# A change to a kernel

A Trainium2 kernel in Tile. Each change is traced through the code before it is run; then its result is given, and at the end why.

## The inputs

From the reference program:

~~~python
D_MODEL = 1024
BATCH = 1
SEQ = 128
DEPTH = 2
DEC_BATCH = 1
DEC_SEQ = 256
PAST_LEN = 128
GRID_W = 64
HEAD_DIM = 64
MIX_W = D_MODEL
A_W = MIX_W // 4
B_W = MIX_W // 2
C_W = MIX_W // 4
A_HEADS = A_W // HEAD_DIM
B_HEADS = B_W // HEAD_DIM
B_KV = B_HEADS // 4
B_GROUP = B_HEADS // B_KV
C_HEADS = C_W // HEAD_DIM
LORA_W = 64
LORA_A = 64
LORA_G = 128
RW_W = 3 * A_W + LORA_W + LORA_A + LORA_G
AT_W = B_W + 2 * B_KV * HEAD_DIM
DN_W = 4 * C_W + 4 * C_HEADS
PROJ_W = RW_W + AT_W + DN_W
WINDOW = 128
BLOCK = 128
CHUNK = 64
CONV_K = 5
ROPE_BASE = 10000.0
ROT_HALF = HEAD_DIM // 2
ROT_PAIRS = ROT_HALF // 2
D_FF = 2816
N_MOD = 9
EPS = 1e-6
LNX_EPS = 64e-5
ATTN_SCALE = HEAD_DIM ** -0.5
NEG_INF = -1e30
kernel_name = 'hybrid_dit_rwkv7_swa_gdn_step'
~~~

The reference program's inputs, by name, type and shape:

~~~text
x_prompt: float32 [1, 128, 1024]
x_sample: float32 [1, 256, 1024]
cache_attn_k: float32 [1, 2, 128, 2, 64]
cache_attn_v: float32 [1, 2, 128, 2, 64]
state_rwkv: float32 [1, 2, 2, 4, 64, 64]
state_delta: float32 [1, 2, 2, 4, 64, 64]
c: float32 [1, 1024]
c_ctx: float32 [1024]
norm_w: float32 [2, 3, 1024]
ada_w: float32 [2, 1024, 9216]
ada_b: float32 [2, 9216]
ffn_w_in: float32 [2, 2, 1024, 5632]
ffn_w_out: float32 [2, 2, 2816, 1024]
w_in: float32 [2, 1024, 2832]
w_out: float32 [2, 1024, 1024]
rwkv_mu: float32 [2, 1024]
rwkv_w0: float32 [2, 2, 256]
rwkv_w2: float32 [2, 2, 64, 256]
rwkv_a0: float32 [2, 2, 256]
rwkv_a2: float32 [2, 2, 64, 256]
rwkv_g2: float32 [2, 128, 256]
rwkv_kk: float32 [2, 256]
rwkv_ka: float32 [2, 256]
rwkv_rk: float32 [2, 256]
rwkv_lnx_w: float32 [2, 256]
rwkv_lnx_b: float32 [2, 256]
attn_sink: float32 [2, 8]
dn_conv: float32 [2, 5, 768]
dn_A_log: float32 [2, 2, 4]
dn_dt_bias: float32 [2, 2, 4]
dn_norm_w: float32 [2, 64]
final_norm_w: float32 [1024]
~~~

## The kernel

This version passes the check below. Parts that the changes do not touch are left out, as marked.

~~~python
from contextlib import ExitStack, contextmanager
import heapq
import numpy as np
import concourse.bass as bass
import concourse.tile as tile
from concourse import mybir
from concourse._compat import with_exitstack
F32 = mybir.dt.float32
F32R = mybir.dt.float32r
BF16 = mybir.dt.bfloat16
I32 = mybir.dt.int32
AF = mybir.ActivationFunctionType
ALU = mybir.AluOpType
AX = mybir.AxisListType
P = 128
DM = 1024
KT = 8
# ... lines 18 to 20 left out
TOK = 384
# ... lines 22 to 32 left out
ROOM = {"kA": "h", "kS": "h", "vt": "h", "pt": "h", "ev": "h", "w0b": "h", "lora": "h", "yb": "r"}
TUNE = {'near': (-1.0, -1.0), 'ahead': 8000.0, 'ahead2': 8000.0, 'finish': 5000.0, 'clock': True, 'dummy': 53.5, 'd1': 3600.0, 'd2': 7000.0}
BIAS = {"ada02": -100000.0, "ada03": -100000.0, "ada04": -100000.0, "ada05": -100000.0, "ada06": -100000.0,
    "ada11": -100000.0, "ada12": -100000.0, "ada13": -100000.0, "ada14": -100000.0, "ada15": -100000.0,
    "ada16": -100000.0, "ada17": -100000.0, "ada18": -100000.0, "attn0.1": 500.0, "attn2.0": 3000.0,
    "attn2.1": 22600.0, "gates.0": 12700.0, "inv0.0": -16400.0, "inv0.1": -22600.0, "inv1.1": -9500.0,
# ... lines 39 to 45 stand in the diff
    c = {}
    c["ident"] = np.eye(P)
    c["sel16"] = u % 32 == np.arange(16)[None, :]
    c["ones_mean"] = np.full((P, P), 1.0 / DM)
    c["blk"] = (u // 64) == (t // 64)
    c["blkm"] = c["blk"] / 64.0
# ... lines 52 to 56 left out
    c["le"] = u <= t
# ... lines 58 to 62 left out
    pos = np.arange(256)
# ... lines 64 to 75 left out
_COFF = {}
_n = 0
for _k, _v in _C.items():
    _COFF[_k] = (_n, _v.shape[1])
    _n += _v.shape[1]
_CW = _n
_CKEEP = _COFF["aplace"][0]
# ... lines 83 to 103 left out
class View:
# ... lines 105 to 110 left out
    def rearrange(self, s, **kw):
        return self._step(lambda a: a.rearrange(s, **kw))
    def to_broadcast(self, shape):
        return self._step(lambda a: a.to_broadcast(shape))
    def partition_broadcast(self, n):
        return self._step(lambda a: a.partition_broadcast(n))
    def bitcast(self, dt):
        return self._step(lambda a: a.bitcast(dt))
# ... lines 119 to 138 left out
class Op:
    __slots__ = ("eng", "meth", "args", "kw", "cost", "lat", "preds", "succs", "bufs", "idx", "cp", "need", "ready",
                 "start", "end", "tset", "label", "group", "seed", "filler", "follows", "pos", "held", "stall", "dma", "alts", "done",
                 "name", "real", "parts", "seq", "lead", "mode", "out", "port")
class _Eng:
    def __init__(self, rec, name):
        self.rec, self.name = rec, name
    def __getattr__(self, meth):
# ... lines 147 to 152 stand in the diff
    AF.Ln: "natural_log_exp_and_others",
    AF.Exp: "natural_log_exp_and_others",
# ... lines 155 to 158 left out
class Recorder:
# ... lines 160 to 162 left out
        self.layer, self.label, self.group, self.seed, self.filler, self.after, self.lead = "", "", None, False, False, (), 0.0
# ... lines 164 to 175 left out
    def tile(self, tag, shape, dtype=F32, name=None):
        b = Buf(self, tag, shape, dtype, f"{name or tag}_{len(self.bufs)}")
        self.bufs.append(b)
        return b.view()
    @contextmanager
    def chain(self):
        self.parts = []
        yield
        parts, self.parts = self.parts, None
        self.add("tensor", "chain", (), {}, parts)
    def add(self, eng, meth, args, kw, parts=None):
# ... lines 187 to 197 left out
        for _, args, kw in op.parts:
# ... lines 199 to 249 left out
    def copy(self, out, in_, pool=True):
        c = [("scalar", "copy", dict(out=out, in_=in_)), ("vector", "tensor_copy", dict(out=out, in_=in_))]
        if pool and in_.buf.tag not in PSUM:
            c.append(("gpsimd", "tensor_copy", dict(out=out, in_=in_)))
        return self.any(*c)
    def scale(self, out, in_, s):
        return self.any(
            ("scalar", "activation", dict(out=out, in_=in_, func=AF.Copy, scale=s)),
            ("vector", "tensor_scalar", dict(out=out, in0=in_, scalar1=s, scalar2=None, op0=ALU.mult)),
        )
    def negate(self, out, in_):
        return self.any(
            ("scalar", "activation", dict(out=out, in_=in_, func=AF.Copy, scale=-1.0)),
            ("vector", "tensor_scalar", dict(out=out, in0=in_, scalar1=-1.0, scalar2=None, op0=ALU.mult)),
        )
    def tt(self, out, in0, in1, op):
        kw = dict(out=out, in0=in0, in1=in1, op=op)
        return self.any(("vector", "tensor_tensor", kw), ("gpsimd", "tensor_tensor", kw))
    def stt(self, **kw):
        return self.vector.scalar_tensor_tensor(**kw)
    def fill(self, out, v):
        return self.any(*[(e, "memset", dict(ap=out, constant=v)) for e in ("gpsimd", "vector")])
    def product(self, m, a, kw):
# ... lines 273 to 281 left out
        rows, wide = up(k), up(mm)
        if dt == F32R:
            rows = wide = P
# ... lines 285 to 296 left out
    def stream(self, t, seq, tiles, speed, mode=None):
        end = t
        for c, full, cells, _, shape, load in seq:
            if shape != mode:
                if mode is not None:
                    t = max([t] + tiles) + SWITCH + load
                mode = shape
# ... lines 304 to 309 left out
    def estimate(self, op):
        _, a, kw = op.parts[0] if op.eng == "tensor" else (0, op.args, op.kw)
# ... lines 312 to 314 left out
        ps = any(v.buf.tag in PSUM for v in views)
# ... lines 316 to 370 left out
    def order(self):
# ... lines 372 to 397 left out
        pos = 0.0
# ... lines 399 to 408 left out
        for tag, t in tags.items():
# ... lines 410 to 419 left out
            t.free, t.live, t.wait = [(0.0, i) for i in range(t.n)], set(), []
# ... lines 421 to 438 left out
        free = dict.fromkeys(engs, 0.0)
# ... lines 440 to 442 left out
        def enter(op):
            if op.lead > 0 or op.pos <= work + (self.ahead2 if op.follows else self.ahead):
# ... lines 445 to 447 left out
            else:
                heapq.heappush(gated, (op.pos - (self.ahead2 if op.follows else self.ahead), op.idx))
        def turn(e, kind, t):
            x = port["gpsimd" if e == "vector" else "vector"] if kind else (0.0, 0.0)
            if kind == 1:
# ... lines 453 to 459 stand in the diff
            if op.need == 0:
                enter(op)
        while len(out) < len(ops):
            progress = False
            for t in tags.values():
                if t.wait and t.free and (stuck or min(t.free)[0] <= now):
# ... lines 466 to 472 left out
            for e in engs:
# ... lines 474 to 479 left out
                while avail[e]:
# ... lines 481 to 493 left out
                    if not ok:
                        t.wait.append((*item, e))
# ... lines 496 to 534 left out
                if e == "tensor" and self.clock and self.dummy and past:
                    while now >= (win + 1) * TICK:
                        win, warm, busy, over = win + 1, busy >= COLS, over, 0.0
                    while past and past[0][0] < now - TICK:
                        dens -= past.pop(0)[1]
                    c = self.dummy if pick is None else ops[pick[1]].cost
                    left = dens + (0.0 if pick is None else ops[pick[1]].held)
                    for x in past:
                        if x[0] > now + c - TICK:
                            break
                        left -= x[1]
                    if left < (self.d2 if pick is None else self.d1):
                        if pick is not None:
                            heapq.heappush(avail[e], pick)
# ... lines 549 to 556 stand in the diff
                        heapq.heappush(wake, free[e])
                        progress = True
# ... lines 559 to 565 left out
                for b in op.bufs:
                    if b.slot is None:
                        t = tags[b.tag]
                        x = min(t.free)
                        t.free.remove(x)
# ... lines 571 to 577 left out
                if e == "tensor":
# ... lines 579 to 582 left out
                    mode = op.out
# ... lines 584 to 613 left out
                for b in op.bufs:
                    b.left -= 1
                    b.last = max(b.last, op.end + op.lat)
                    if b.left == 0:
# ... lines 618 to 620 left out
                        heapq.heappush(wake, b.last)
# ... lines 622 to 627 left out
            if not progress:
                while wake and wake[0] <= now:
# ... lines 630 to 632 left out
                    continue
                if not wake:
# ... lines 635 to 646 stand in the diff
            ps = self.pools[1].tile([P, 512], F32, name="idle_ps")[:]
# ... lines 648 to 654 stand in the diff
                    pool = self.pools[1] if b.tag in PSUM else self.pools[2] if b.tag.startswith("dram") else self.pools[0]
                    b.real = pool.tile(b.shape, b.dtype, tag=f"{b.tag}_{b.slot}", name=b.name)[:]
# ... lines 657 to 661 left out
            for meth, args, kw in op.parts if op.eng == "tensor" else [(op.meth, op.args, op.kw)]:
                ins = getattr(getattr(self.nc, op.eng), meth)(*[fix(x) for x in args], **{k: fix(x) for k, x in kw.items()})
                op.name.append(getattr(getattr(ins, "ins", ins), "name", None))
# ... lines 665 to 669 left out
def hybrid_step(ctx: ExitStack, tc: tile.TileContext, ins, outs, dbg=None, depth=DEPTH):
    dbg = dbg or {}
    I = ins
# ... lines 673 to 679 left out
    def u2(name, dt=F32):
        return ut(name, dt)[:, 0:2 * TOK].rearrange("p (t c) -> p t c", t=2)
    def tt(name, w=TOK, dt=F32):
        return nc.tile("t", [P, w], dt, name)
    def bank(name="ps"):
        return nc.tile("ps", [P, 512], F32, name)
    def small(name, shape, dt=F32):
        return nc.tile(name, shape, dt, name)
# ... lines 688 to 695 left out
    cst = small("cst", [P, _CKEEP])
# ... lines 697 to 702 left out
    def C(name):
        o, w = _COFF[name]
        return cst[:, o:o + w]
    ident = C("ident")
# ... lines 707 to 738 left out
        ps = bank("aps")
# ... lines 740 to 780 left out
        ps = bank("aps3")
# ... lines 782 to 806 left out
        sc = nc.tile("dram_ada", [4, 2, DM], F32, "adas")
# ... lines 808 to 813 left out
        ps = bank("aps2")
# ... lines 815 to 817 left out
    def scaled(l, n, k):
        x = cur.xs[k] = nc.tile("u", [P, 2 * NC2], F32R, "xs")
        hi, lo = x[:, 0:NC2], x[:, NC2:2 * NC2]
# ... lines 821 to 838 left out
        ps = bank("rps")
# ... lines 840 to 843 left out
    def split_w(raw, nk, w=P):
        hi = nc.tile("w", [P, KT, P], F32R, "whi")
        lo = nc.tile("w", [P, KT, P], F32R, "wlo")
        nc.scalar.copy(out=hi[:, 0:nk, 0:w], in_=raw[:, 0:nk, 0:w])
# ... lines 848 to 853 left out
    def mm3(ps, wc, k, a, n, first, last, m=P):
        hi, lo = wc
        ah, al = a[:, 0:n], a[:, n:2 * n]
        nc.tensor.matmul(ps, lhsT=hi[:, k, 0:m], rhs=ah, start=first, stop=False)
        nc.tensor.matmul(ps, lhsT=hi[:, k, 0:m], rhs=al, start=False, stop=False)
        nc.tensor.matmul(ps, lhsT=lo[:, k, 0:m], rhs=ah, start=False, stop=last)
    def normed(wc, ps, m=P):
# ... lines 861 to 870 left out
    def ffn(l, f, nxt, side):
# ... lines 872 to 875 left out
        for t in range(NH):
# ... lines 877 to 884 left out
            s4 = nc.tile("s4", [P, 4], F32, "s4")
# ... lines 886 to 909 left out
    def turned(k):
        if k == 0:
            cur.yt = [[ut("yt")[:, 0:512] for _ in range(3)] for _ in range(2)]
        xw = tt("xw")
        nc.scale(xw, xT[:, k, :], V("final_w", k))
        ps = bank("yps")
        for t in range(3):
            nc.tensor.transpose(ps[:, t * P:(t + 1) * P], xw[:, t * P:(t + 1) * P], ident)
        for t in range(3):
            nc.copy(cur.yt[k // 4][t][:, (k % 4) * P:(k % 4 + 1) * P], ps[:, t * P:(t + 1) * P])
    def nxt_norm(l, n):
        def f(k):
            if l < depth:
                scaled(l, n, k)
            else:
# ... lines 925 to 930 stand in the diff
        prj = [None] * 14
        def new_prj(i):
            x = ut("prj")
            for j in range(2):
                for a, b in ((0, 2), (130, 132), (388, 390)):
                    nc.fill(x[:, j * PADW + a:j * PADW + b], 0.0)
                prj[i + j] = x[:, j * PADW:(j + 1) * PADW]
        def evac(ps, dst):
            s4 = nc.tile("s4", [P, 4], F32, "s4")
            nc.scalar.copy(out=s4[:, 0:2], in_=ps[:, TOK:NC2])
            gt = tt("pg")
            nc.vector.tensor_tensor(out=gt, in0=ps[:, 0:TOK], in1=rstd, op=ALU.mult)
            for g, (a, b) in enumerate(GRP):
# ... lines 944 to 949 left out
        two = lambda x: [x[:, a:b] for a, b in GRP]
# ... lines 951 to 996 left out
        def unit(dst, src, scale_in, post):
# ... lines 998 to 1000 left out
            nc.tensor.matmul(ps[:, 0:TOK], lhsT=C("blk"), rhs=sq, start=True, stop=True)
            rin = tt("urin")
            nc.scalar.activation(out=rin, in_=ps[:, 0:TOK], func=AF.Ln, bias=eps_t)
            nc.scalar.activation(out=rin, in_=rin, func=AF.Exp, scale=-0.5)
            nc.stt(out=dst, in0=src, scalar=post, in1=rin, op0=ALU.mult, op1=ALU.mult)
        tok = [None] * 3
        def token_major(i, src):
            x = u2("tok").rearrange("p t c -> p (t c)")
            tok[i] = [x[:, b * 256:(b + 1) * 256] for b in range(3)]
            for b in range(3):
                ps = bank("tokp")
                for t in range(2):
                    nc.tensor.transpose(ps[:, t * P:(t + 1) * P], src[:, t, b * P:(b + 1) * P], ident)
                nc.copy(tok[i][b], ps[:, 0:256])
        bonus = u2("bonus")
# ... lines 1016 to 1022 stand in the diff
        def whole(s1, m):
            x = s1[4 * m:4 * m + 24].rearrange("(m c) x -> m (c x)", c=4)[:, 0:P * P]
            return x.rearrange("m (p q) -> p m q", p=P)
        def new_l(S, kind, d, name="L"):
            S.L[d][kind] = ut(name)[:, 0:768].rearrange("p (m c) -> p m c", m=6)
        def put_l(S, kind, d, t):
            if kind not in zs:
                zs[kind] = nc.tile("dram_s1", [96, 32 * P + 32], F32, "s1")
            nc.sync.dma_start(out=whole(zs[kind], (d * 2 + t) * 6), in_=S.L[d][kind])
        def rwkv_pre(t):
            nc.label = f"preR{t}"
            S = st[t]
# ... lines 1035 to 1040 left out
            S.mid = nc.tile("mid", [P, 2, 2, 3], F32, "mid")
            S.step = nc.tile("step", [P, 2], F32, "step")
            kds = []
            for d in range(2):
# ... lines 1045 to 1067 left out
                first, last = (0, 128) if d == 0 else (128, 0)
# ... lines 1069 to 1088 left out
            nc.tensor.matmul(ps[:, 0:TOK], lhsT=C("blk"), rhs=bq, start=True, stop=True)
            nc.vector.tensor_tensor(out=bonus[:, t, :], in0=ps[:, 0:TOK], in1=sh[4 + t], op=ALU.mult)
        def delta_pre(t):
# ... lines 1092 to 1096 left out
            S.gam = nc.tile("gam", [P, 2, 3], F32, "gam")
# ... lines 1098 to 1150 left out
        def stage_inv(kind):
# ... lines 1152 to 1162 left out
            for c in range(31, 0, -1):
                w = 32 - c
                p3 = pr[:, 0:c * w].rearrange("q (a b) -> q a b", a=c)
                nc.tt(p3, R[:, 0:c, c:c + 1].to_broadcast([112, c, w]), Z[:, c:c + 1, c:32].to_broadcast([112, c, w]), ALU.mult)
                nc.tt(Z[:, 0:c, c:32], Z[:, 0:c, c:32], p3, ALU.subtract)
            nc.copy(ZT, Z.rearrange("q r t -> q t r"))
            zc[kind] = [nc.tile("b", [P, 24, 32], F32, nm) for nm in ("Zc", "ZTc")]
            for src, dst, nm in zip((Z, ZT), zc[kind], ("dram_s2", "dram_s3")):
# ... lines 1171 to 1173 left out
                nc.sync.dma_start(out=dst, in_=s2.rearrange("m q t -> q m t"))
        def stage_lev(kind):
# ... lines 1176 to 1183 stand in the diff
                    M = slice((d * 2 + t) * 6, (d * 2 + t) * 6 + 6)
                    nc.sync.dma_start(out=L, in_=whole(zs[kind], M.start))
                    Zc, ZTc = (x[:, M, :] for x in zc[kind])
                    Y = S.Y[d][kind] = ut("Y")[:, 0:768].rearrange("p (m c) -> p m c", m=6)
                    A = tt("A").rearrange("p (m c) -> p m c", m=6)
                    nc.fill(Y, 0.0)
                    nc.fill(A, 0.0)
                    for c in range(4):
                        q = slice(32 * c, 32 * c + 32)
                        a = slice(32 * (c % 2), 32 * (c % 2) + 32)
# ... lines 1194 to 1245 stand in the diff
        s0 = small("s0", [P, 2, 2, 2, 64])
        nc.sync.dma_start(out=s0, in_=I["states"][l])
        srn = small("srn", [P, 2, 2, 64])
        def zero_bank(ps):
            ps.buf.free_order = True
# ... lines 1251 to 1389 stand in the diff
            nc.copy(x[:, 0:TOK], y, pool=False)
            nc.tt(x[:, TOK:2 * TOK], y, x[:, 0:TOK], ALU.subtract)
        def blk_mean(src):
            ps = bank("bm")
            nc.tensor.matmul(ps[:, 0:TOK], lhsT=C("blkm"), rhs=src, start=True, stop=True)
            return ps[:, 0:TOK]
        def rsq(ps, eps):
            rin = tt("rsq")
            nc.scalar.activation(out=rin, in_=ps, func=AF.Ln, bias=eps)
            nc.scalar.activation(out=rin, in_=rin, func=AF.Exp, scale=-0.5)
            return rin
        def out_rwkv(t, po):
# ... lines 1402 to 1424 left out
        vt = ut("vt")[:, 0:512].rearrange("p (b c) -> p b c", b=4)
# ... lines 1426 to 1445 left out
        def attn(b):
# ... lines 1447 to 1450 left out
            for kv in range(2):
# ... lines 1452 to 1454 left out
                step = 4 if b == 0 else 2
                for g0 in range(0, 4, step):
                    mxs = nc.tile("mxs", [P, 4, step], F32, "mxs")
# ... lines 1458 to 1491 left out
            for q in range(w // P):
                pts = []
                for pe in pes:
                    ps = bank("ptp")
                    for g in range(4):
                        nc.tensor.transpose(ps[:, blkc(g)], pe[g][:, blkc(q)], ident)
                    pts.append(ut("pt")[:, 0:512])
                    nc.copy(pts[-1], ps)
                with nc.chain():
                    for kv, pt in enumerate(pts):
                        nc.tensor.matmul(pv[half(kv), :], lhsT=vt[:, 0 if b == 0 else 1 + q, half(kv)], rhs=pt, start=(q == 0), stop=(q == w // P - 1))
            p3 = pv.rearrange("p (g c) -> p g c", g=4)
            for q in range(2):
                nc.scalar.copy(out=yb[q][:, :, blkc(b)], in_=p3[:, 2 * q:2 * q + 2, :])
        def scan(t, step, out, name):
# ... lines 1507 to 1514 stand in the diff
            rwkv_pre(t)
        stage_inv(0)
        nc.label = "prD"
        cop = [u2("co") for _ in range(3)]
# ... lines 1519 to 1539 left out
        ps = bank("pab")
# ... lines 1541 to 1551 left out
        ps = bank("abp")
        for b in range(3):
            nc.tensor.matmul(ps[:, b * 16:(b + 1) * 16], lhsT=abT[:, b * P:(b + 1) * P], rhs=C("sel16"), start=True, stop=True)
        ab = small("ab", [P, 3, 16])
# ... lines 1556 to 1562 stand in the diff
        nc.vector.scalar_tensor_tensor(out=z1, in0=z0, scalar=-1.0, in1=z0, op0=ALU.mult, op1=ALU.min)
        nc.scalar.activation(out=z1, in_=z1, func=AF.Exp)
        nc.vector.tensor_scalar(out=z2, in0=z1, scalar1=1.0, scalar2=None, op0=ALU.add)
        nc.vector.scalar_tensor_tensor(out=z3, in0=z2, scalar=-1.0, in1=z1, op0=ALU.add, op1=ALU.subtract)
        nc.vector.reciprocal(out=z4, in_=z2)
        nc.vector.tensor_tensor(out=z3, in0=z3, in1=z4, op=ALU.mult)
        nc.scalar.activation(out=z2, in_=z2, func=AF.Ln)
        nc.vector.scalar_tensor_tensor(out=z0, in0=z0, scalar=0.0, in1=z2, op0=ALU.max, op1=ALU.add)
        nc.vector.tensor_tensor(out=z0, in0=z0, in1=z3, op=ALU.subtract)
        gl = small("gl", [P, 3, 8])
        nc.vector.scalar_tensor_tensor(out=gl, in0=z0, scalar=-1.0, in1=nA[:, None, :].to_broadcast([P, 3, 8]), op0=ALU.mult, op1=ALU.mult)
        ps = bank("gcum")
        for q, nm in enumerate(("le", "ge", "gt", "lt")):
            nc.tensor.matmul(ps[:, q * 12:(q + 1) * 12], lhsT=C(nm), rhs=gl[:, :, (q % 2) * 4:(q % 2) * 4 + 4], start=True, stop=True)
        cg = small("cg", [P, 24])
        nc.copy(cg.rearrange("p (d h b) -> p d h b", d=2, h=4), ps[:, 0:24].rearrange("p (d b h) -> p d h b", d=2, b=3))
        eg = small("eg", [P, 4, 3, 4])
        nc.scalar.activation(out=eg.rearrange("p q b h -> p (q b h)"), in_=ps[:, 0:48], func=AF.Exp)
        neg = small("neg", [P, 2, 3, 4])
# ... lines 1582 to 1587 stand in the diff
        nc.negate(cr, ps[0:24, 0:P])
        cdr = nc.tile("dram_c", [24, P], F32, "cdr")
# ... lines 1590 to 1594 left out
        qn, kn = cop[0], cop[1]
        token_major(1, cop[2])
        token_major(2, kn)
        nc.label = "prA"
        aq = [u2("aq"), u2("aq")]
# ... lines 1600 to 1652 left out
    ps = bank("fps")
# ... lines 1654 to 1665 left out
_OUTS = [
    (1, 128, 1024), (1, 256, 1024), (DEPTH, 128, 128), (DEPTH, 128, 128), (DEPTH, 128, 2, 2, 64), (1, 2, 2, 4, 64, 64),
]
def _build(nc, arrays, dbg=None, **kw):
# ... lines 1670 to 1672 left out
    outs = [nc.dram_tensor(f"out_{i}", s, F32, kind="ExternalOutput").ap() for i, s in enumerate(_OUTS)]
# ... lines 1674 to 1677 left out
def _arrays(inputs):
    I = {n: np.asarray(a) for n, a in inputs.items()}
    cat = np.concatenate
    A = {}
    cst = np.zeros((P, _CW), np.float32)
# ... lines 1683 to 1688 left out
    cols = [I[n].reshape(-1, P) for n in ("norm_w", "ada_b", "final_norm_w", "rwkv_mu", "rwkv_a0")]
# ... lines 1690 to 1696 left out
    tiles = lambda w: w.reshape(*w.shape[:-2], w.shape[-2] // P, P, w.shape[-1] // P, P)
# ... lines 1698 to 1709 left out
    st = np.stack([I["state_rwkv"][0].swapaxes(-1, -2), I["state_delta"][0]], 1)
# ... lines 1711 to 1727 left out
~~~

## The check

Each version is built for the chip and then run in the instruction-level simulator with its race detector on. The run must end, and the outputs must be finite and agree with the reference within bounds. A version can fail by a data race, a semaphore race, a deadlock, NaN or inf, wrong values, a read of memory that it has not written, or a refusal by the build. The simulator fills memory that was never written with NaN and refuses most reads of bytes that still belong to an earlier tile. Tile gives a tile its slot at its first write; tiles of one tag take their slots in the order in which the code first writes them, while other ready work may be reordered; a deadlock over slots is found when the kernel is built.

## Change 1, to the kernel above

~~~diff
--- before.py
+++ after.py
@@ -39,7 +39,7 @@
     "lev0.0": -900.0, "lev1.0": 800.0, "lev1.1": -21400.0, "prA.1": -3000.0, "prD.0": -20100.0, "prD.1": 4700.0,
     "preD0.0": 7000.0, "preD1.0": 500.0, "preD1.1": 26600.0, "preR0.0": 5700.0, "preR1.1": -3200.0,
     "scD0.0": -24700.0, "scD0.1": -11900.0, "scD1.1": -3000.0, "scR0.1": -600.0, "scR1.1": -11300.0}
-PLACES = {"u": 30, "r": 3, "w": 6, "a": 3, "b": 2, "h": 5, "t": 10, "ps": 7, "mxs": 2, "dram_ada": 2, "dram_s1": 2, "dram_s2": 2, "dram_s3": 2, "s4": 6, "sqr": 4}
+PLACES = {"u": 30, "r": 3, "w": 6, "a": 3, "b": 2, "h": 5, "t": 10, "ps": 7, "mxs": 2, "dram_ada": 2, "dram_s1": 2, "dram_s2": 2, "dram_s3": 2, "s4": 6, "sqr": 2}
 def _consts():
     i = np.arange(P)
     u, t = i[:, None], i[None, :]
@@ -147,6 +147,12 @@
         return lambda *a, **k: self.rec.add(self.name, meth, a, k)
 TICK, COLS = 10240 / 3, 3060.0
 SWITCH = 95.0
+_HALF = (slice(0, 64), slice(64, P))
+IDLE = {
+    (P, 64): [(slice(0, P), c, 0) for c in _HALF],
+    (64, P): [(r, slice(0, P), q) for q, r in enumerate(_HALF)],
+    (64, 64): [(r, c, q) for q, r in enumerate(_HALF) for c in _HALF],
+}
 _OUT = ("out", "ap", "accum_out")
 PSUM = ("ps",)
 TSETS = {
@@ -453,7 +459,7 @@
                 return max(t, x[1])
             return max(t, x[0], x[1] if kind == 3 else 0.0)
         win, busy, over, warm, ndum, past, dens, colt = 0, 0.0, 0.0, False, 0, [], 0.0, [0.0] * 16
-        mode, nsw = (P, P), 0
+        mode, nsw, idle = (P, P), 0, []
         bus, tset, now, out, emit, wake, stuck = 0.0, None, 0.0, [], [], [], False
         port = {"vector": [0.0, 0.0], "gpsimd": [0.0, 0.0]}
         for op in ops:
@@ -549,8 +555,13 @@
                         c = self.dummy * (1 if warm else 2)
                         ndum += 1
                         emit.append(None)
-                        free[e] = max([now] + colt) + c + (SWITCH + 12.0 if mode != (P, P) else 0.0)
-                        colt, mode = [free[e]] * 16, (P, P)
+                        if mode in IDLE:
+                            free[e] = max([now] + colt) + c + 13.0 * (len(IDLE[mode]) - 1)
+                        else:
+                            free[e] = max([now] + colt) + c + (SWITCH + 12.0 if mode != (P, P) else 0.0)
+                            mode = (P, P)
+                        idle.append(mode)
+                        colt = [free[e]] * 16
                         busy += self.dummy * 2.4
                         dens += self.dummy * 2.4
                         past.append((now, self.dummy * 2.4))
@@ -635,12 +646,13 @@
                     raise RuntimeError("no instruction can be issued: " + str({t: (len(x.live), x.n) for t, x in tags.items()}))
                 now = heapq.heappop(wake)
             stuck = False
-        self.tags, self.ndum, self.nsw = tags, ndum, nsw
+        self.tags, self.ndum, self.nsw, self.idle = tags, ndum, nsw, idle
         self.span, self.order_ = max(free.values()), out
         return emit
     def issue(self):
         cur = None
         emit = self.order()
+        idle = list(self.idle)
         if self.ndum:
             n = int(2.4 * self.dummy) & -32
             z = self.pools[0].tile([P, n], BF16, name="idle_z")[:]
@@ -648,7 +660,8 @@
             self.nc.vector.memset(z, 0.0)
         for op in emit:
             if op is None:
-                self.nc.tensor.matmul(ps[:, 0:n], lhsT=z[:, 0:P], rhs=z, start=True, stop=True)
+                for rows, cols, q in IDLE.get(idle.pop(0), ((slice(0, P), slice(0, P), 0),)):
+                    self.nc.tensor.matmul(ps[cols, q * n:q * n + n], lhsT=z[rows, 0:cols.stop - cols.start], rhs=z[rows], start=True, stop=True)
                 continue
             for b in op.bufs:
                 if b.real is None:
@@ -925,6 +938,7 @@
                 turned(k)
             square(k)
         return f
+    ORDER = {0: (0, 1, 2), 1: (0, 2, 1)}
     def mixer(l):
         make_rstd()
         rstd = cur.rstd
@@ -1016,7 +1030,7 @@
         zc, zs = {}, {}
         st = [K(), K()]
         for S in st:
-            S.L, S.Y, S.s, S.e, S.q = [[None, None], [None, None]], [[None, None], [None, None]], {}, {}, {}
+            S.L, S.Y, S.s, S.e, S.q = [[None, None], [None, None]], [[None, None], [None, None]], None, None, None
         b3 = lambda x: x.rearrange("p (b c) -> p b c", b=3)
         half = lambda hh: slice(64 * hh, 64 * hh + 64)
         blkc = lambda b: slice(b * P, (b + 1) * P)
@@ -1176,8 +1190,9 @@
             nc.label = f"lev{kind}"
             p6 = lambda x, w: x[:, 0:6 * w].rearrange("p (m c) -> p m c", m=6)
             lo, hi = slice(0, 64), slice(64, 128)
+            lohi = [(slice(64 * e, 64 * e + 32), slice(64 * e + 32, 64 * e + 64)) for e in range(2)]
             for t in range(2):
-                S, last = st[t], []
+                S, As, Ls, Zs = st[t], [], [], []
                 for d in range(2):
                     new_l(S, kind, d, "L2")
                     L = S.L[d][kind]
@@ -1194,52 +1209,57 @@
                         nc.copy(Y[q, :, q], (Zc, ZTc)[d][q])
                         if (c < 2) == (d == 0):
                             nc.copy(A[q, :, a], (ZTc, Zc)[d][q])
-                    ps = bank("q1")
-                    Q = tt("Q1", 192).rearrange("p (m c) -> p m c", m=6)
-                    lohi = [(slice(64 * e, 64 * e + 32), slice(64 * e + 32, 64 * e + 64)) for e in range(2)]
-                    with nc.chain():
+                    As.append(A)
+                    Ls.append(L)
+                    Zs.append((Zc, ZTc))
+                Ys = [S.Y[d][kind] for d in range(2)]
+                ps = bank("q1")
+                Q = tt("Q1")
+                with nc.chain():
+                    for d in range(2):
                         for m in range(6):
                             for l2, h2 in lohi:
-                                nc.tensor.matmul(ps[h2, m * 32:m * 32 + 32], lhsT=L[l2, m, h2], rhs=ZTc[l2, m, :], start=True, stop=True)
-                    for l2, h2 in lohi:
-                        nc.negate(Q[h2], p6(ps, 32)[h2])
-                    pz, pt = bank("z1"), bank("z2")
-                    with nc.chain():
+                                nc.tensor.matmul(ps[h2, (6 * d + m) * 32:(6 * d + m) * 32 + 32], lhsT=Ls[d][l2, m, h2], rhs=Zs[d][1][l2, m, :], start=True, stop=True)
+                for l2, h2 in lohi:
+                    nc.negate(Q[h2, :], ps[h2, 0:TOK])
+                Q = Q.rearrange("p (m c) -> p m c", m=12)
+                pz, pt = bank("z1"), bank("z2")
+                with nc.chain():
+                    for d in range(2):
                         for m in range(6):
-                            cs = slice(m * 32, m * 32 + 32)
+                            cs = slice((6 * d + m) * 32, (6 * d + m) * 32 + 32)
                             for l2, h2 in lohi:
-                                nc.tensor.matmul(pz[l2, cs], lhsT=Q[h2, m, :], rhs=Zc[h2, m, :], start=True, stop=True)
+                                nc.tensor.matmul(pz[l2, cs], lhsT=Q[h2, 6 * d + m, :], rhs=Zs[d][0][h2, m, :], start=True, stop=True)
                             for l2, h2 in lohi:
-                                nc.tensor.matmul(pt[h2, cs], lhsT=Zc[h2, m, :], rhs=Q[h2, m, :], start=True, stop=True)
+                                nc.tensor.matmul(pt[h2, cs], lhsT=Zs[d][0][h2, m, :], rhs=Q[h2, 6 * d + m, :], start=True, stop=True)
+                for d in range(2):
                     for e, (l2, h2) in enumerate(lohi):
-                        z3, t3 = p6(pz, 32)[l2], p6(pt, 32)[h2]
+                        z3, t3 = (p6(x[:, 192 * d:192 * d + 192], 32) for x in (pz, pt))
                         if d == 0:
-                            nc.copy(Y[l2, :, h2], z3)
+                            nc.copy(Ys[d][l2, :, h2], z3[l2])
                             if e == 0:
-                                nc.copy(A[h2, :, 0:32], t3)
+                                nc.copy(As[d][h2, :, 0:32], t3[h2])
                         else:
-                            nc.copy(Y[h2, :, l2], t3)
+                            nc.copy(Ys[d][h2, :, l2], t3[h2])
                             if e == 1:
-                                nc.copy(A[l2, :, 32:64], z3)
-                    ps = bank("q2")
-                    Q = tt("Q2").rearrange("p (m c) -> p m c", m=6)
-                    for m in range(6):
-                        x = A[lo, m, :] if d == 0 else Y[lo, m, lo]
-                        nc.tensor.matmul(ps[hi, m * 64:m * 64 + 64], lhsT=L[lo, m, hi], rhs=x, start=True, stop=True)
-                    nc.negate(Q[hi], p6(ps, 64)[hi])
-                    last.append((Q, A, Y))
+                                nc.copy(As[d][l2, :, 32:64], z3[l2])
+                ps = [bank("q2") for _ in range(2)]
+                Q = [tt("Q2").rearrange("p (m c) -> p m c", m=6) for _ in range(2)]
+                with nc.chain():
+                    for d in range(2):
+                        for m in range(6):
+                            x = As[d][lo, m, :] if d == 0 else Ys[d][lo, m, lo]
+                            nc.tensor.matmul(ps[d][hi, m * 64:m * 64 + 64], lhsT=Ls[d][lo, m, hi], rhs=x, start=True, stop=True)
+                for d in range(2):
+                    nc.negate(Q[d][hi], p6(ps[d], 64)[hi])
                 pz = [bank("z3") for _ in range(2)]
                 with nc.chain():
                     for m in range(6):
-                        for d, (Q, A, Y) in enumerate(last):
-                            x, y = (Q[hi, m, :], Y[hi, m, hi]) if d == 0 else (A[hi, m, :], Q[hi, m, :])
+                        for d in range(2):
+                            x, y = (Q[d][hi, m, :], Ys[d][hi, m, hi]) if d == 0 else (As[d][hi, m, :], Q[d][hi, m, :])
                             nc.tensor.matmul(pz[d][(lo, hi)[d], m * 64:m * 64 + 64], lhsT=x, rhs=y, start=True, stop=True)
-                for d, (Q, A, Y) in enumerate(last):
-                    if d == 0:
-                        nc.copy(Y[lo, :, hi], p6(pz[d], 64)[lo])
-                    else:
-                        nc.copy(Y[hi, :, lo], p6(pz[d], 64)[hi])
-        ORDER = {0: (0, 1, 2), 1: (0, 2, 1)}
+                nc.copy(Ys[0][lo, :, hi], p6(pz[0], 64)[lo])
+                nc.copy(Ys[1][hi, :, lo], p6(pz[1], 64)[hi])
         twice = lambda x: x[:, None, :].to_broadcast([P, 2, 64])
         heads = lambda x: x.rearrange("p (a c) -> p a c", a=2)
         nc.label = ""
@@ -1251,139 +1271,168 @@
             with nc.chain():
                 for b in range(3):
                     nc.tensor.matmul(ps[:, blkc(b)], lhsT=zerob, rhs=amask[:, 0, 0, :], start=(b == 0), stop=False)
-        def rwkv_step(t, d, pos, po):
+        def rwkv_step(t, pos, po):
             nc.label = f"scR{t}"
             S = st[t]
-            b = ORDER[d][pos]
-            last = pos == 2 and d == 1
+            bs = [ORDER[d][pos] for d in range(2)]
+            dirs = list(enumerate(bs))
+            at = lambda d, hh: slice(d * P + 64 * hh, d * P + 64 * hh + 64)
             if pos == 1:
-                S.s[d] = nc.tile("sc0", [P, 64], F32, "sc0")
-                nc.scale(S.s[d], s0[:, 0, d, t, :], S.mid[:, d, 0, b:b + 1])
-                S.q[d] = nc.tile("sqr", [P, P], F32, "sq0")
-                nc.stt(out=heads(S.q[d]), in0=twice(s0[:, 0, d, t, :]), scalar=S.mid[:, d, 0, b:b + 1], in1=heads(C("blk")), op0=ALU.mult, op1=ALU.mult)
-            SQ = S.q.get(d)
-            G2 = u2("G")
-            nc.fill(G2, 0.0)
-            mo = _COFF[("le", "ge")[d]][0]
-            pg = [bank("gram") for _ in range(2)]
-            with nc.chain():
+                S.s = nc.tile("sc0", [P, 2, 64], F32, "sc0")
+                S.q = nc.tile("sqr", [P, 2, P], F32, "sq0")
+                for d, b in dirs:
+                    nc.scale(S.s[:, d, :], s0[:, 0, d, t, :], S.mid[:, d, 0, b:b + 1])
+                    nc.stt(out=heads(S.q[:, d, :]), in0=twice(s0[:, 0, d, t, :]), scalar=S.mid[:, d, 0, b:b + 1], in1=heads(C("blk")), op0=ALU.mult, op1=ALU.mult)
+            SQ = S.q
+            G = []
+            for d, b in dirs:
+                G2 = u2("G")
+                nc.fill(G2, 0.0)
+                mo = _COFF[("le", "ge")[d]][0]
+                pg = [bank("gram") for _ in range(2)]
+                with nc.chain():
+                    for hh in range(2):
+                        o = half(hh)
+                        nc.tensor.matmul(pg[hh][:, 0:P], lhsT=S.bt[o, d, b, :], rhs=S.kr[d][o, b, 1, :], start=True, stop=True)
+                    for hh in range(2):
+                        o = half(hh)
+                        nc.tensor.matmul(pg[hh][:, P:3 * P], lhsT=S.kt[o, d, b, :], rhs=S.kr[d][o, b].rearrange("p a c -> p (a c)"), start=True, stop=True)
                 for hh in range(2):
-                    o = half(hh)
-                    nc.tensor.matmul(pg[hh][:, 0:P], lhsT=S.bt[o, d, b, :], rhs=S.kr[d][o, b, 1, :], start=True, stop=True)
-                for hh in range(2):
-                    o = half(hh)
-                    nc.tensor.matmul(pg[hh][:, P:3 * P], lhsT=S.kt[o, d, b, :], rhs=S.kr[d][o, b].rearrange("p a c -> p (a c)"), start=True, stop=True)
-            for hh in range(2):
-                nc.vector.copy_predicated(out=G2[:, hh, :], mask=cst[:, mo:mo + TOK].bitcast(I32), data=pg[hh][:, 0:TOK])
-            ps = bank("btk")
-            nc.tensor.transpose(ps[:, 0:P], S.bt[:, d, b, :], ident)
-            nc.tensor.transpose(ps[:, P:2 * P], S.kt[:, d, b, :], ident)
-            bk = tt("bk", 2 * P).rearrange("p (a c) -> p a c", a=2)
-            nc.copy(bk.rearrange("p a c -> p (a c)"), ps[:, 0:2 * P])
-            vh = [tok[0][b][:, t * P + 64 * hh:t * P + 64 * hh + 64] for hh in range(2)]
-            vp = tt("vp", P)
+                    nc.vector.copy_predicated(out=G2[:, hh, :], mask=cst[:, mo:mo + TOK].bitcast(I32), data=pg[hh][:, 0:TOK])
+                G.append(G2)
+            if pos < 2:
+                ps = bank("btk")
+                with nc.chain():
+                    for d, b in dirs:
+                        nc.tensor.transpose(ps[:, blkc(2 * d)], S.bt[:, d, b, :], ident)
+                        nc.tensor.transpose(ps[:, blkc(2 * d + 1)], S.kt[:, d, b, :], ident)
+                bk = []
+                for d in range(2):
+                    bk.append(tt("bk", 2 * P).rearrange("p (a c) -> p a c", a=2))
+                    nc.copy(bk[d].rearrange("p a c -> p (a c)"), ps[:, 2 * d * P:2 * d * P + 2 * P])
+            vh = [[tok[0][b][:, t * P + 64 * hh:t * P + 64 * hh + 64] for hh in range(2)] for b in bs]
             ps = bank("w1")
             with nc.chain():
-                for hh in range(2):
-                    for c in range(2):
-                        nc.tensor.matmul(ps[half(c), half(hh)], lhsT=G2[:, hh, P + 64 * c:P + 64 * c + 64], rhs=vh[hh], start=(hh == 0 or pos == 0), stop=(pos == 0))
+                for d in range(2):
+                    for hh in range(2):
+                        for c in range(2):
+                            nc.tensor.matmul(
+                                ps[half(c), at(d, hh)], lhsT=G[d][:, hh, P + 64 * c:P + 64 * c + 64], rhs=vh[d][hh],
+                                start=(d == hh == 0 or pos == 0), stop=(pos == 0),
+                            )
             if pos:
                 with nc.chain():
-                    for c in range(2):
-                        nc.tensor.matmul(ps[half(c), 0:P], lhsT=S.kr[d][:, b, 0, half(c)], rhs=SQ, start=False, stop=True)
-            nc.copy(vp, ps[:, 0:P])
+                    for d, b in dirs:
+                        for c in range(2):
+                            nc.tensor.matmul(ps[half(c), blkc(d)], lhsT=S.kr[d][:, b, 0, half(c)], rhs=SQ[:, d, :], start=False, stop=True)
+            vp = tt("vp", 2 * P)
+            nc.copy(vp, ps[:, 0:2 * P])
             ps = bank("w2")
             with nc.chain():
-                for hh in range(2):
-                    for c in range(2):
-                        nc.tensor.matmul(ps[half(c), half(hh)], lhsT=S.Y[d][0][:, 3 * hh + b, half(c)], rhs=vp[:, half(hh)], start=True, stop=True)
-            W = tt("W", P)
-            nc.copy(W, ps[:, 0:P])
+                for d, b in dirs:
+                    for hh in range(2):
+                        for c in range(2):
+                            nc.tensor.matmul(ps[half(c), at(d, hh)], lhsT=S.Y[d][0][:, 3 * hh + b, half(c)], rhs=vp[:, at(d, hh)], start=True, stop=True)
+            W = tt("W", 2 * P)
+            nc.copy(W, ps[:, 0:2 * P])
             if pos < 2:
                 ps = bank("sn")
                 with nc.chain():
+                    for d in range(2):
+                        for hh in range(2):
+                            o = half(hh)
+                            nc.tensor.matmul(ps[o, half(d)], lhsT=bk[d][:, 1, o], rhs=vh[d][hh], start=(d == 0), stop=False)
+                with nc.chain():
+                    for d in range(2):
+                        for hh in range(2):
+                            o = half(hh)
+                            nc.tensor.matmul(ps[o, half(d)], lhsT=bk[d][:, 0, o], rhs=W[:, at(d, hh)], start=False, stop=True)
+                if pos == 0:
+                    for d, b in dirs:
+                        nc.vector.tensor_scalar(out=srn[:, d, t, :], in0=ps[:, half(d)], scalar1=S.mid[:, d, 1, b:b + 1], scalar2=None, op0=ALU.mult)
+                else:
+                    S1 = nc.tile("sc1", [P, 2, 64], F32, "sc1")
+                    nc.vector.tensor_tensor(out=S1, in0=heads(ps[:, 0:P]), in1=S.s, op=ALU.add)
+                    S.q = nc.tile("sqr", [P, 2, P], F32, "sq1")
+                    for d in range(2):
+                        nc.stt(out=heads(S.q[:, d, :]), in0=twice(S1[:, d, :]), scalar=S.step[:, d:d + 1], in1=heads(C("blk")), op0=ALU.mult, op1=ALU.mult)
+            with nc.chain():
+                for d, b in dirs:
                     for hh in range(2):
-                        o = half(hh)
-                        nc.tensor.matmul(ps[o, 0:64], lhsT=bk[:, 1, o], rhs=vh[hh], start=True, stop=False)
-                with nc.chain():
-                    for hh in range(2):
-                        o = half(hh)
-                        nc.tensor.matmul(ps[o, 0:64], lhsT=bk[:, 0, o], rhs=W[:, o], start=False, stop=True)
-                if pos == 0:
-                    nc.vector.tensor_scalar(out=srn[:, d, t, :], in0=ps[:, 0:64], scalar1=S.mid[:, d, 1, b:b + 1], scalar2=None, op0=ALU.mult)
-                else:
-                    S1 = nc.tile("sc1", [P, 64], F32, "sc1")
-                    nc.vector.tensor_tensor(out=S1, in0=ps[:, 0:64], in1=S.s[d], op=ALU.add)
-                    S.q[d] = nc.tile("sqr", [P, P], F32, "sq1")
-                    nc.stt(out=heads(S.q[d]), in0=twice(S1), scalar=S.step[:, d:d + 1], in1=heads(C("blk")), op0=ALU.mult, op1=ALU.mult)
-            with nc.chain():
-                for hh in range(2):
-                    nc.tensor.matmul(po[half(hh), blkc(b)], lhsT=vh[hh], rhs=G2[:, hh, 2 * P:3 * P], start=False, stop=False)
+                        nc.tensor.matmul(po[half(hh), blkc(b)], lhsT=vh[d][hh], rhs=G[d][:, hh, 2 * P:3 * P], start=False, stop=False)
             if pos:
                 with nc.chain():
+                    for d, b in dirs:
+                        for hh in range(2):
+                            nc.tensor.matmul(po[half(hh), blkc(b)], lhsT=SQ[:, d, half(hh)], rhs=S.kr[d][:, b, 1, :], start=False, stop=False)
+            with nc.chain():
+                for d, b in dirs:
                     for hh in range(2):
-                        nc.tensor.matmul(po[half(hh), blkc(b)], lhsT=SQ[:, half(hh)], rhs=S.kr[d][:, b, 1, :], start=False, stop=False)
-            with nc.chain():
-                for hh in range(2):
-                    o = half(hh)
-                    nc.tensor.matmul(po[o, blkc(b)], lhsT=W[:, o], rhs=G2[:, hh, 0:P], start=False, stop=last)
-        def delta_step(t, d, pos, po):
+                        nc.tensor.matmul(po[half(hh), blkc(b)], lhsT=W[:, at(d, hh)], rhs=G[d][:, hh, 0:P], start=False, stop=(pos == 2 and d == 1))
+        def delta_step(t, pos, po):
             nc.label = f"scD{t}"
             S = st[t]
-            b = ORDER[d][pos]
-            last = pos == 2 and d == 1
+            bs = [ORDER[d][pos] for d in range(2)]
+            dirs = list(enumerate(bs))
+            at = lambda d, hh: slice(d * P + 64 * hh, d * P + 64 * hh + 64)
+            four = lambda x: x.rearrange("p (x c) -> p x c", x=4)
             if pos == 1:
-                S.e[d] = s0[:, 1, d, t, :]
-            S0 = S.e.get(d)
+                S.e = s0[:, 1, :, t, :]
+            vt = [tok[1][b][:, t * P:(t + 1) * P] for b in bs]
             if pos:
-                SQ = nc.tile("sqr", [P, P], F32, "eq")
-                nc.tt(heads(SQ), twice(S0), heads(C("blk")), ALU.mult)
-            vt = tok[1][b][:, t * P:(t + 1) * P]
-            if pos:
-                vp = tt("dvp", P)
+                SQ = nc.tile("sqr", [P, 2, P], F32, "eq")
+                nc.tt(
+                    SQ.rearrange("p d (a c) -> p d a c", a=2), S.e[:, :, None, :].to_broadcast([P, 2, 2, 64]),
+                    heads(C("blk"))[:, None, :, :].to_broadcast([P, 2, 2, 64]), ALU.mult,
+                )
                 ps = bank("ks")
                 with nc.chain():
-                    for c in range(2):
-                        nc.tensor.matmul(ps[half(c), 0:P], lhsT=kn[:, t, b * P + 64 * c:b * P + 64 * c + 64], rhs=SQ, start=True, stop=True)
-                for hh in range(2):
-                    o = half(hh)
-                    h = 2 * t + hh
-                    nc.vector.scalar_tensor_tensor(out=vp[:, o], in0=ps[:, o], scalar=neg[:, d, b, h:h + 1], in1=vt[:, o], op0=ALU.mult, op1=ALU.add)
-            else:
-                vp = vt
+                    for d, b in dirs:
+                        for c in range(2):
+                            nc.tensor.matmul(ps[half(c), blkc(d)], lhsT=kn[:, t, b * P + 64 * c:b * P + 64 * c + 64], rhs=SQ[:, d, :], start=True, stop=True)
+                vp = tt("dvp", 2 * P)
+                for d, b in dirs:
+                    for hh in range(2):
+                        h = 2 * t + hh
+                        nc.vector.scalar_tensor_tensor(
+                            out=vp[:, at(d, hh)], in0=ps[:, at(d, hh)], scalar=neg[:, d, b, h:h + 1], in1=vt[d][:, half(hh)], op0=ALU.mult, op1=ALU.add
+                        )
+                vt = [vp[:, blkc(d)] for d in range(2)]
             ps = bank("yu")
             with nc.chain():
-                for hh in range(2):
-                    for c in range(2):
-                        nc.tensor.matmul(ps[half(c), half(hh)], lhsT=S.Y[d][1][:, 3 * hh + b, half(c)], rhs=vp[:, half(hh)], start=True, stop=True)
-            U = tt("U", 2 * P).rearrange("p (a c) -> p a c", a=2)
-            for hh in range(2):
-                o = half(hh)
-                h = 2 * t + hh
-                nc.scale(U[:, 0, o], ps[:, o], beta[:, b, d * 4 + h:d * 4 + h + 1])
-                if pos < 2:
-                    nc.scale(U[:, 1, o], ps[:, o], ber[:, d, b, h:h + 1])
+                for d, b in dirs:
+                    for hh in range(2):
+                        for c in range(2):
+                            nc.tensor.matmul(ps[half(c), at(d, hh)], lhsT=S.Y[d][1][:, 3 * hh + b, half(c)], rhs=vt[d][:, half(hh)], start=True, stop=True)
+            U = []
+            for x in (bp, rp)[0:2 if pos < 2 else 1]:
+                U.append(tt("U", 2 * P))
+                nc.vector.tensor_tensor(out=four(U[-1]), in0=four(ps[:, 0:2 * P]), in1=x[:, pos, t, :, None].to_broadcast([P, 4, 64]), op=ALU.mult)
             if pos < 2:
                 ps = bank("sd")
                 with nc.chain():
-                    for hh in range(2):
-                        nc.tensor.matmul(ps[half(hh), 0:64], lhsT=tok[2][b][:, t * P + 64 * hh:t * P + 64 * hh + 64], rhs=U[:, 1, half(hh)], start=True, stop=True)
-                sn = nc.tile("sd", [P, 64], F32, "sd")
+                    for d, b in dirs:
+                        for hh in range(2):
+                            nc.tensor.matmul(ps[half(hh), half(d)], lhsT=tok[2][b][:, t * P + 64 * hh:t * P + 64 * hh + 64], rhs=U[1][:, at(d, hh)], start=True, stop=True)
+                sn = nc.tile("sd", [P, 2, 64], F32, "sd")
                 if pos == 0:
-                    nc.copy(sn, ps[:, 0:64])
-                    nc.sync.dma_start(out=outs[5][0, l, d, 2 * t:2 * t + 2].rearrange("h k v -> (h k) v"), in_=sn)
+                    nc.copy(sn.rearrange("p d c -> p (d c)"), ps[:, 0:P])
+                    for d in range(2):
+                        nc.sync.dma_start(out=outs[5][0, l, d, 2 * t:2 * t + 2].rearrange("h k v -> (h k) v"), in_=sn[:, d, :])
                 else:
-                    nc.vector.scalar_tensor_tensor(out=sn, in0=S0, scalar=S.gam[:, d, b:b + 1], in1=ps[:, 0:64], op0=ALU.mult, op1=ALU.add)
+                    for d, b in dirs:
+                        nc.vector.scalar_tensor_tensor(out=sn[:, d, :], in0=S.e[:, d, :], scalar=S.gam[:, d, b:b + 1], in1=ps[:, half(d)], op0=ALU.mult, op1=ALU.add)
             if pos:
                 with nc.chain():
+                    for d, b in dirs:
+                        for hh in range(2):
+                            nc.tensor.matmul(po[half(hh), blkc(b)], lhsT=SQ[:, d, half(hh)], rhs=S.qd[:, d, blkc(b)], start=False, stop=False)
+            with nc.chain():
+                for d, b in dirs:
                     for hh in range(2):
-                        nc.tensor.matmul(po[half(hh), blkc(b)], lhsT=SQ[:, half(hh)], rhs=S.qd[:, d, blkc(b)], start=False, stop=False)
-            with nc.chain():
-                for hh in range(2):
-                    o = half(hh)
-                    nc.tensor.matmul(po[o, blkc(b)], lhsT=U[:, 0, o], rhs=S.D[d][hh][:, b, :], start=False, stop=last)
+                        nc.tensor.matmul(po[half(hh), blkc(b)], lhsT=U[0][:, at(d, hh)], rhs=S.D[d][hh][:, b, :], start=False, stop=(pos == 2 and d == 1))
             if pos == 1:
-                S.e[d] = sn
+                S.e = sn
         ys = {}
         def split_y(k, y):
             x = ys[k] = nc.tile("u", [P, 2 * TOK], F32R, "y")
@@ -1507,8 +1556,7 @@
             po = bank(name)
             zero_bank(po)
             for pos in range(3):
-                for d in range(2):
-                    step(t, d, pos, po)
+                step(t, pos, po)
             out(t, po)
         token_major(0, shp[2])
         for t in range(2):
@@ -1556,7 +1604,8 @@
         nc.vector.tensor_copy(out=ab.rearrange("p b c -> p (b c)"), in_=ps[:, 0:48])
         beta = small("beta", [P, 3, 8])
         nc.scalar.activation(out=beta, in_=ab[:, :, 8:16], func=AF.Sigmoid)
-        z0, z1, z2, z3, z4 = (small(f"z{q}", [P, 3, 8]) for q in range(5))
+        zt = tt("zt", 120).rearrange("p (q b h) -> p q b h", q=5, b=3)
+        z0, z1, z2, z3, z4 = (zt[:, q] for q in range(5))
         nA = small("nA", [P, 8])
         nc.scalar.activation(out=nA, in_=dnb[:, 1, :], func=AF.Exp)
         nc.vector.tensor_tensor(out=z0, in0=ab[:, :, 0:8], in1=dnb[:, 0, None, :].to_broadcast([P, 3, 8]), op=ALU.add)
@@ -1582,6 +1631,12 @@
         nc.vector.tensor_scalar(out=neg, in0=eg[:, 0:2], scalar1=-1.0, scalar2=None, op0=ALU.mult)
         ber = small("ber", [P, 2, 3, 4])
         nc.vector.tensor_tensor(out=ber, in0=eg[:, 2:4], in1=beta.rearrange("p b (d h) -> p d b h", d=2), op=ALU.mult)
+        bp, rp = (small(f"scan{q}", [P, 3, 2, 4]) for q in range(2))
+        pair = lambda x: x.rearrange("p (t h) -> p t h", t=2)
+        for x, of in ((bp, lambda d, b: beta[:, b, 4 * d:4 * d + 4]), (rp, lambda d, b: ber[:, d, b, :])):
+            for d in range(2):
+                for pos in range(3):
+                    nc.copy(x[:, pos, :, 2 * d:2 * d + 2], pair(of(d, ORDER[d][pos])), pool=False)
         ps = bank("ctp")
         nc.tensor.transpose(ps[0:24, 0:P], cg, ident)
         cr = tt("cr", P)[0:24]
~~~

### Trace

1. Hunks in order.
- `PLACES`: `"sqr"` goes from 4 slots to 2, each tile now [P,2,P].
- `IDLE` and `order`: the tiling mode of each filler matmul is recorded in `idle`.
- `issue`: a filler becomes 1, 2 or 4 matmuls into `idle_ps`.
- `ORDER` moves above `mixer`; `S.s`, `S.e`, `S.q` start as None.
- `stage_lev`: both directions share banks q1, z1, z2; `Q1` is 384 wide.
- `rwkv_step`, `delta_step`, `scan`: both directions in one step; tiles of 2P columns; tags sc0, sc1, sd, sqr doubled.
- `z0..z4` become slices of one `t` tile; new `bp`, `rp`.

2. Filler shapes. `n = int(2.4*53.5) & -32` = 128. Mode (64,64) gives rows 0:64 with q=0 and rows 64:128 with q=1, each with both column halves. `lhsT=z[rows, 0:64]`, `rhs=z[rows]`, output `ps[cols, q*128:q*128+128]`. Shapes agree, columns stay below 256 of 512, and `z` is memset before use. `idle.append` runs once per `emit.append(None)`, so `idle.pop(0)` stays aligned.

3. Filler banks. Do two row tiles write one bank and quadrant? `ps` is the single tile `idle_ps`, [P,512] F32, one 2 KiB bank.
- Mode (64,P): `ps[0:128, 0:128]` from rows 0:64, then `ps[0:128, 128:256]` from rows 64:128. Same bank, all four quadrants, back to back.
- Mode (64,64): the first matmul (rows 0:64) and the third (rows 64:128) both write partitions 0:64; the second and fourth both write 64:128.
- The Trainium skill, "PSUM — Partial Sum Buffer", states that two TensorE writes from different row tiles of one tiling mode into one bank and quadrant collide, and that disjoint columns do not keep accesses to a bank apart. Tile gives two TensorE instructions queue order only. The loop in `issue` adds no wait, and `q*n` moves only the column.
- The kernel's gram pairs, on two row tiles, use separate banks, `pg = [bank("gram") for _ in range(2)]`; the filler does not. Mode (P,64) is column tiling on disjoint partitions and is legal.

4. Is a 64-row mode ever current when a filler is issued? `mode = op.out` follows each tensor op. The gram chain ends with `lhsT=S.kt[o, d, b, :]`, 64 rows by 128 columns, twice per step over 3 positions, 2 tiles and 2 layers: 24 such chains. The q2 chain and z3 chain of `stage_lev` use 64 by 64. After q2 the z3 chain waits on `nc.negate(Q[d][hi], ...)`, so TensorE may have nothing to pick, and then `left < self.d2` (7000) issues a filler. Within `IDLE` the mode is not reset, so fillers repeat in it. The lines that set `op.out` and round shapes (`up`) are left out. The conflict therefore depends on the build's schedule, but many points offer it.

5. `stage_lev`, q1. Columns `(6*d+m)*32`: d=0,m=0 gives 0:32; d=1,m=0 gives 192:224; d=1,m=5 gives 352:384 = TOK. Rows 0:32 write partitions 32:64 and rows 64:96 write 96:128: different quadrants. `nc.negate(Q[h2, :], ps[h2, 0:TOK])` reads only written partitions, and `Q` is read only at `h2`.

6. z1, z2, q2, z3. `pz[l2, cs]` and `pt[h2, cs]`: in each bank rows 32:64 and 96:128 go to different quadrants. `p6(x[:, 192*d:192*d+192], 32)` selects that direction's six blocks; copies match the old targets. `ps[d][hi, m*64:...]` ends at 384, one row tile. `pz[d]` both use rows `hi`, in separate banks. `Zs[d][1]` is ZTc and `Zs[d][0]` is Zc, as before. All reads fall on written bytes.

7. Bank w1 written-bits. pos 0: every matmul has start and stop, no accumulation. pos 1 and 2: `start=(d == hh == 0 or pos == 0)` holds for c=0 (partitions 0:64) and c=1 (64:128), clearing the bank on their own quadrants. Columns 64:128, 128:192, 192:256 then find clear bits and overwrite. The second chain adds on `blkc(d)`, 0:128 and 128:256. By the written bits the sum is right.

8. Bank sn. `start=(d == 0)` on hh=0 and hh=1 clears each partition half; d=1 writes columns 64:128 on clear bits; by the written bits the second chain then adds `W[:, at(d, hh)]`. `heads(ps[:, 0:P])` is [P,2,64] by direction, matching `S.s`. `bk` exists only for `pos < 2` and is read only there; btk columns reach 512 exactly.

9. `sqr` slots. rwkv pos 1: `sq0` is written, then `sq1` while `SQ` (sq0) still feeds the `po` chain: two live. pos 2 reads `sq1` only. Delta holds `eq` per step. If two scans interleave, a third tile waits for a slot; a worst case has two rwkv scans each holding `sq0` and each needing `sq1`. `sq0`'s last reader is the `po` chain, which needs `S.kr` and `SQ` as data but not `sq1`, so it can free the slot; whether `po` accumulation order binds more lies in left-out lines. Bytes: 2×1024 equals the old 4×512. A deadlock is not shown.

10. PSUM slots, 7. `po` is held per scan; `pg` pairs free after `copy_predicated`; btk frees after two copies; `stage_lev` needs two at once. `t` has 10 slots: `stage_lev` holds two A plus two Q2; rwkv two bk, vp, W. No cycle is visible.

11. Delta. `bp[:, pos, t, 2*d+hh]` = `beta[:, b, 4*d + 2*t + hh]` through `pair`; `four(ps[:, 0:2*P])` block index is `2*d+hh`, equal to `at(d, hh)`/64. All 3×2×4 entries are written before the scans. Broadcast operand [P,4,64] with one PSUM input is legal on VectorE. `S.e = s0[:, 1, :, t, :]` is [P,2,64]; at pos 2 it is `sn` from pos 1. Tag `sd` is not in `PLACES`; pos 0's tile frees after its two DMAs, pos 1's after pos 2. The SQ product has three free dims. `vt` is local and does not touch the attention `vt`.

12. `po` accumulation. pos 1: d=0 block 1, d=1 block 2; pos 2: the reverse; pos 0: both add on block 0. All use `start=False` after `zero_bank`, so order changes only rounding. `zt` is 5×3×8 = 120 columns, each slice written before read. Growth of sc0, sc1, sd, scan0, scan1 is under 1 KiB, offset partly by the removed z tiles.

13. Weighing. The merged scan and level code close on shapes, written-bits and first writes. The open fault found here is step 3: unsynchronised writes by two row tiles into `idle_ps`, certain whenever a filler falls in mode (64,P) or (64,64), which step 4 makes likely. A slot deadlock or lack of space at build would come earlier but is not shown by the printed lines. The forecast is a PSUM bank conflict reported by the race detector.

Verdict before the run: it fails with a data race (chance of passing: 27 in 100).

### Result

The version failed with a data race.

~~~text
PsumBankConflict: PSUM bank conflict (core 0): PE WRITE(idle_ps_66) and the earlier PE WRITE(idle_ps_66) both use PSUM bank 0, partitions 0-31, and nothing orders them: the earlier instruction is PE instruction #2575 and engine PE is only synchronized with PE instructions through #2420. PSUM collision: two Tensor Engine matmuls from different row tiles (stationary operands at SBUF partitions 0 and 64, tiling mode 64x128) write the same PSUM bank quadrant (partitions 0-127 and 0-127) without ordering. The PE array runs different row tiles of one tiling mode concurrently; on trn2 this is NRT error 1004 (PSUM_COLLISION) at 4 or more fp32 columns per matmul and silently wrong sums at 1-2 columns.
Prior Instruction I-3941 :  PE Matmult out=[dt.float32@idle_ps_66_set:[[512, 128], [1, 128]]] in=[dt.bfloat16@idle_z_65_set:[[128, 64], [1, 128]], dt.bfloat16@idle_z_65_set:[[128, 64], [1, 128]]] start_tensor_calc=True stop_tensor_calc=True tile_size=(64, 128) tile_position=(0, 0) ldweights=False 
Current Instruction I-3942 :  PE Matmult out=[dt.float32@idle_ps_66_set+128:[[512, 128], [1, 128]]] in=[dt.bfloat16@idle_z_65_set+8192:[[128, 64], [1, 128]], dt.bfloat16@idle_z_65_set+8192:[[128, 64], [1, 128]]] start_tensor_calc=True stop_tensor_calc=True tile_size=(64, 128) tile_position=(64, 0) ldweights=False 
~~~

## Why change 1 failed

Another version passed the same check. Against the failing version:

~~~diff
--- before.py
+++ after.py
@@ -147,12 +147,7 @@
         return lambda *a, **k: self.rec.add(self.name, meth, a, k)
 TICK, COLS = 10240 / 3, 3060.0
 SWITCH = 95.0
-_HALF = (slice(0, 64), slice(64, P))
-IDLE = {
-    (P, 64): [(slice(0, P), c, 0) for c in _HALF],
-    (64, P): [(r, slice(0, P), q) for q, r in enumerate(_HALF)],
-    (64, 64): [(r, c, q) for q, r in enumerate(_HALF) for c in _HALF],
-}
+IDLE = {(P, 64): (slice(0, 64), slice(64, P))}
 _OUT = ("out", "ap", "accum_out")
 PSUM = ("ps",)
 TSETS = {
@@ -660,8 +655,8 @@
             self.nc.vector.memset(z, 0.0)
         for op in emit:
             if op is None:
-                for rows, cols, q in IDLE.get(idle.pop(0), ((slice(0, P), slice(0, P), 0),)):
-                    self.nc.tensor.matmul(ps[cols, q * n:q * n + n], lhsT=z[rows, 0:cols.stop - cols.start], rhs=z[rows], start=True, stop=True)
+                for c in IDLE.get(idle.pop(0), (slice(0, P),)):
+                    self.nc.tensor.matmul(ps[c, 0:n], lhsT=z[:, 0:c.stop - c.start], rhs=z, start=True, stop=True)
                 continue
             for b in op.bufs:
                 if b.real is None:
@@ -1324,7 +1319,7 @@
                 with nc.chain():
                     for d, b in dirs:
                         for c in range(2):
-                            nc.tensor.matmul(ps[half(c), blkc(d)], lhsT=S.kr[d][:, b, 0, half(c)], rhs=SQ[:, d, :], start=False, stop=True)
+                            nc.tensor.matmul(ps[half(c), blkc(d)], lhsT=S.kr[d][:, b, 0, half(c)], rhs=SQ[:, d, :], start=False, stop=(d == 1))
             vp = tt("vp", 2 * P)
             nc.copy(vp, ps[:, 0:2 * P])
             ps = bank("w2")
@@ -1346,7 +1341,7 @@
                     for d in range(2):
                         for hh in range(2):
                             o = half(hh)
-                            nc.tensor.matmul(ps[o, half(d)], lhsT=bk[d][:, 0, o], rhs=W[:, at(d, hh)], start=False, stop=True)
+                            nc.tensor.matmul(ps[o, half(d)], lhsT=bk[d][:, 0, o], rhs=W[:, at(d, hh)], start=False, stop=(d == 1))
                 if pos == 0:
                     for d, b in dirs:
                         nc.vector.tensor_scalar(out=srn[:, d, t, :], in0=ps[:, half(d)], scalar1=S.mid[:, d, 1, b:b + 1], scalar2=None, op0=ALU.mult)
~~~

The race is in the filler loop of `issue`. `idle_ps` is one [P, 512] F32 tile, one bank. With `n` = 128 and mode `(64, P)`, `IDLE` yields two matmuls: `z[0:64]` into `ps[0:128, 0:128]`, then `z[64:128]` into `ps[0:128, 128:256]`. These match I-3941 and I-3942: `tile_size=(64, 128)`, positions (0, 0) and (64, 0), output offset +128, and `idle_z` offset 8192 = 64×128.

The message states the rule: row tiles of one tiling mode run concurrently and must not write one bank quadrant unordered. The Trainium skill, "PSUM — Partial Sum Buffer", agrees. `q * n` moves only the columns, and PE is synchronized only through #2420 while the earlier write is #2575.

The earlier passing kernel also wrote `idle_ps` repeatedly without waits, but from the full 128-row `z[:, 0:P]`, a single row tile.

The repair cuts `IDLE` to `(P, 64)` and uses `lhsT=z[:, ...]` into `ps[c, 0:n]`. That leaves column tiles on partitions 0:64 and 64:128, while 64-row modes fall to the `else` branch and a full (P, P) filler. No filler loads a 64-row tile any more, so this cures the fault. The passing version also changes two `stop=True` flags in `rwkv_step` to `stop=(d == 1)`. They do not touch `idle_ps`, and the runs shown do not tell whether they were needed.

Nobody reads `idle_ps`, yet at 128 fp32 columns per matmul both sources give error 1004 on trn2, so a chip run would likely end with that status (not run).

The trace in hindsight. Step 3 decided it, naming the (64,P) pair and columns the message reports. The result settles step 4: a filler does fall in that mode. Step 4 rested on the left-out lines for `op.out` and `up`.

Step 4 counts correctly: "3 positions, 2 tiles and 2 layers: 24 such chains". The step has one gram chain per direction, two per step, each ending in `S.kt`, so 2×3×2×2 = 24 holds.

Steps 9 and 10 rested partly on left-out lines. The program built and ran, so no slot deadlock or lack of space arose, and the passing version keeps `"sqr": 2`. The trace named no second fault.

To carry over. When a change splits a matmul, even a filler whose output nobody reads, into pieces with stationary operands at different start partitions, check that no two row tiles of one tiling mode write the same PSUM bank and quadrant without a wait or an explicit drain between them; a column offset inside the bank does not separate them.
